# A change to a kernel

A Trainium2 kernel in raw Bass. Each change is traced through the code before it is run; then its result is given, and at the end why.

## The inputs

From the reference program:

~~~python
D_MODEL = 1024
BATCH = 1
SEQ = 256
DEPTH = 1
GRID_W = 64
D_MIX = D_MODEL
EPS = 1e-6
CONV_W = 256
CONV_K = 3
NA_HEADS = 4
NA_DH = 64
NA_W = NA_HEADS * NA_DH
NA_KH = 8
NA_KW = 16
GDN_HEADS = 4
GDN_DK = 128
GDN_DV = 128
GDN_W = GDN_HEADS * GDN_DV
GDN_CONV_K = 3
GDN_CHUNK = 64
GDN_QKV = 2 * GDN_HEADS * GDN_DK + GDN_W
IN_SPLITS = (CONV_W, CONV_W, CONV_W, NA_W, NA_W, NA_W, GDN_QKV, GDN_W, 2 * GDN_HEADS, 2 * GDN_HEADS)
D_IN = 3 * CONV_W + 3 * NA_W + GDN_QKV + GDN_W + 4 * GDN_HEADS
N_GROUPS = 4
EXPERTS_PER_GROUP = 8
N_EXPERTS = N_GROUPS * EXPERTS_PER_GROUP
TOP_K = 2
D_EXPERT = 512
MOE_BLOCK = 256
GLA_HEADS = 4
GLA_DK = 64
GLA_DV = 128
GLA_RANK = 16
GLA_TAU = 16.0
GLA_CHUNK = 64
MOBA_HEADS = 8
MOBA_HD = 64
MOBA_BLOCK = 256
MOBA_TOPK = 3
MOBA_QCHUNK = 64
ROPE_THETA = 10000.0
MIX_WIDTH = GLA_HEADS * GLA_DV + MOBA_HEADS * MOBA_HD
IN_WIDTH = sum(IN_SPLITS_2)
PEER_HEADS = 8
PEER_NKEYS = 128
PEER_N = PEER_NKEYS * PEER_NKEYS
PEER_QDIM = 256
def setup_inputs(seed=0):
    out = dict(first_inputs(seed))
    for name, value in second_inputs(seed + 1).items():
        if name != "x":
            out[name + "_2"] = value
    return out
def setup_inputs(seed=0):
    import zlib
    import numpy as np
    out = dict(_drawn_inputs(seed))
    spreads = {}
    factors = {'norm_mix_w': 4.188,
     'norm_ffn_w': 3.7,
     'na_rpb': 7.917,
     'gdn_a_log': 2.82,
     'gdn_norm_w': 8.0,
     'router_group_b': 8.0,
     'router_expert_b': 28.648,
     'norm1_w_2': 3.247,
     'gla_b_alpha_2': 3.115,
     'gla_out_norm_w_2': 6.069,
     'moba_q_norm_w_2': 8.0,
     'moba_k_norm_w_2': 8.0,
     'mix_scale_2': 16.398,
     'norm2_w_2': 64.0,
     'peer_w_query_2': 3.62,
     'peer_subkeys_2': 3.635,
     'peer_u_2': 4.283,
     'peer_v_2': 3.717}
    for name, (base, spread) in spreads.items():
        noise = np.random.default_rng([zlib.crc32(name.encode()), seed]).standard_normal(out[name].shape)
        drawn = base * np.exp(spread * noise) if base else spread * noise
        out[name] = __import__('jax').numpy.asarray(drawn.astype(out[name].dtype))
    for name, factor in factors.items():
        out[name] = (out[name] * factor).astype(out[name].dtype)
    return out
~~~

## The kernel

This version passes the check below. Parts that the changes do not touch are left out, as marked.

~~~python
from contextlib import ExitStack
import numpy as np
import concourse.bass as bass
from concourse import mybir
F32 = mybir.dt.float32
U32 = mybir.dt.uint32
ALU = mybir.AluOpType
ACT = mybir.ActivationFunctionType
AX = mybir.AxisListType
P = 128
T = 256
TT = T // P
D = 1024
# ... lines 14 to 19 left out
ROW_W, N_ROWS = 64, T // 64
# ... lines 21 to 25 left out
N_EXP, N_GRP, EPG = 32, 4, 8
# ... lines 27 to 33 left out
RING = 6
# ... lines 35 to 78 left out
def window_bias(rpb):
    tok = np.arange(T)
    row, col = tok // ROW_W, tok % ROW_W
# ... lines 82 to 89 left out
def head_jobs():
    jobs = [("xT0", 4, "D"), ("xT1", 5, "D"), ("xT2", 6, "A"), ("xT3", 7, "A"), ("ada0", 0, "D"), ("ada2", 1, "D"),
# ... lines 92 to 140 left out
    add("ad7", "A")
    add("bc6", "D")
    add("uB0", "A")
    add("uB1", "A")
# ... lines 145 to 147 left out
    jobs += [("yT0", 4, "A"), ("yT1", 5, "A")]
    return jobs
# ... lines 150 to 159 left out
HEAD_TILES = ([("ada", n, f"ada{n}", n) for n in (0, 2)] + [("in", 4, "k1", 4)]
# ... lines 161 to 168 left out
class Jobs:
    def __init__(self, jobs, ops=(), banks=8):
        self.banks = banks
        self.names = [name for name, _ in jobs]
        self.engine = dict(jobs)
        self.at = {name: i for i, (name, _) in enumerate(jobs)}
        self.ops = dict(ops)
        assert len(self.at) == len(jobs)
    def bank(self, name):
        return self.at[name] % self.banks
# ... lines 179 to 183 left out
    def before(self, name):
        return self.names[self.at[name] - self.banks] if self.at[name] >= self.banks else None
def expert_jobs():
    jobs = [("g00", "D"), ("g01", "D")]
    for p in range(PAIRS):
        jobs += [(f"a{p}", "A"), (f"b{p}", "D")]
        if p < PAIRS - 1:
            jobs += [(f"g{p + 1}0", "D"), (f"g{p + 1}1", "D")]
        jobs.append((f"at{p}", "D"))
        if p:
            jobs += [(f"sc{p - 1}{n}", "D") for n in range(4)]
        jobs.append((f"pt{p}", "D"))
        jobs += [(f"y{p}0", "D"), (f"y{p}1", "D")]
    return jobs + [(f"sc{PAIRS - 1}{n}", "D") for n in range(4)]
LATE_QUERIES = ((0, 2), (1, 0), (1, 1), (1, 2), (0, 3), (1, 3))
STEPS = 5
def block2_jobs():
    def some(eng, *names):
        return [(name, eng) for name in names]
    jobs = some("A", "nT00") + some("D", "nT01") + some("A", "pq0", "pk0") + some("D", "sr0", "gr0", "gqk0")
    jobs += some("A", "nT10") + some("D", "nT11") + some("A", "pv0", "al0", "gvv0") + some("D", "qT0", "kT0")
    jobs += some("A", "ggt0") + some("D", "s00", "s01", "s02", "s03") + some("A", "pq1", "pk1") + some("D", "sr1")
# ... lines 206 to 215 stand in the diff
MID = Jobs([("w00", "D"), ("w01", "D"), ("w10", "D"), ("w11", "D"), ("h00", "A"), ("h01", "D"), ("h10", "A"),
            ("h11", "D"), ("lg", "D"), ("rk", "D")], ops=[("rk", 2)])
BLK2 = Jobs(block2_jobs(), ops=[(f"{n}{t}", 2) for n in ("pq", "pk", "al") for t in range(TT)]
            + [(f"go{t}{p}", 3) for t in range(TT) for p in range(2)] + [(f"s1{g}", 2) for g in range(4)]
            + [(f"{n}T{t}0", 4) for n in "nx" for t in range(TT)], banks=6)
# ... lines 221 to 241 stand in the diff
            + [(i, 1) for i in range(n - 8, n)])
PICKS = batches(16 * TT * PH)
UV_PLAN = uv_plan(16 * TT * PH)
UV_TURN = [sum(UV_PLAN[m][0] == UV_PLAN[i][0] for m in range(i + 1)) for i in range(len(UV_PLAN))]
B2_LAST = ("pq1", "pk1", "gqk1", "pv1", "gvv1", "ggt1")
PAIRS = N_EXP // 2
# ... lines 248 to 255 left out
    def wait(self, more=0):
# ... lines 257 to 259 left out
def two_blocks(nc, io):
    ctx = ExitStack()
    with ctx:
        def sb(name, shape, dt=F32):
            return ctx.enter_context(nc.sbuf_tensor(name, shape, dt))
        def sem(name):
            return ctx.enter_context(nc.semaphore(name))
        ring = sb("ring", [P, RING, 4096])
        x = sb("x", [P, TT, D])
        hT = sb("hT", [P, KC, T])
        mod = sb("mod", [P, 4, D])
# ... lines 271 to 275 left out
        work = sb("work", [P, WORK])
# ... lines 277 to 279 left out
        def W(at, *shape):
            n = 1
            for s in shape:
                n *= s
            assert at + n <= WORK
            v = work[:, at:at + n]
            if len(shape) == 2:
                v = v.rearrange("p (a b) -> p a b", a=shape[0])
            if len(shape) == 3:
                v = v.rearrange("p (a b c) -> p a b c", a=shape[0], b=shape[1])
            return v
# ... lines 291 to 306 left out
        part = W(7712, 2, 512)
# ... lines 308 to 334 left out
        act_d = W(8960, 4, T)
# ... lines 336 to 348 left out
        elm = R(TT, N_EXP)
# ... lines 350 to 375 left out
        kst = W(14336, TT, LH, LDK)
        st = [None] + [W(14848 + 256 * c, LH // 2, LDV) for c in range(3)]
        sc = [W(4096, AH, P), W(4096, AH, T)]
        pT = [W(1024, AH, P), W(2048, AH, 2, P)]
        qT = [W(0, AH // 2, P), hT[:, 0:AH // 2, P:T]]
        kT = mod[:, 1, :].rearrange("p (b n) -> p b n", n=T)
        subT = mod[:, 2:4, :].rearrange("p a (c n) -> p (a c) n", n=PK)
        qp = [[W(9216, 4, P), W(8192, 4, P), W(6656, 4, P), W(6656, 4, P)],
              [W(7168, 4, P), W(6656, 4, P), W(7168, 4, P), W(7168, 4, P)]]
        scores = [[W(7168 if g == 0 else 4096 + 512 * g, 4, PK) for g in range(4)], [W(2048 + 512 * g, 4, PK) for g in range(4)]]
        NG = PH // 2
        N_ROUTE, N_STEP = TT * NG, TT * PH
        cand = W(10240, 2, 16, 16)
        oh = W(10752, 2, 16, 16)
        sv = W(11264, 4, 16)
# ... lines 391 to 399 left out
        gates = W(11680, N_ROUTE, 2, 16)
# ... lines 401 to 446 left out
        ps = [ctx.enter_context(nc.psum_tensor(f"ps{i}", [P, 512], F32)) for i in range(8)]
        landed = [sem(f"landed{i}") for i in range(RING)]
        w_used = sem("w_used")
# ... lines 450 to 465 left out
        head_landed = [sem(f"head_landed{i}") for i in range(RING)]
# ... lines 467 to 514 left out
        s_done = sem("s_done")
        s_free = sem("s_free")
# ... lines 517 to 531 left out
        b2 = sem("b2")
        b2_d = sem("b2_d")
        b2_a = sem("b2_a")
# ... lines 535 to 538 left out
        tok_ready = sem("tok_ready")
# ... lines 540 to 551 left out
        uv_landed = [sem(f"uv_landed{i}") for i in range(UV_PLACES)]
# ... lines 553 to 561 left out
        N_HEAD = len(HEAD_TILES) + 2
        N_MOE = 3 * N_EXP
        tiles2 = [io["w_in_2"][n, :, :] for n in range(6)]
        tiles2 += [io["w_out_2"][n, :, :] for n in range(2)]
        tiles2 += [io["peer_w_query"][n, :, :] for n in range(4)]
# ... lines 567 to 573 stand in the diff
                return uv_own[place - 12]
            return ring[:, (3 + place // 2) % RING, place % 2 * 2 * D:place % 2 * 2 * D + 2 * D]
        def u_row(i):
            return uv_rows(i)[:, 0:D]
# ... lines 578 to 580 left out
        def _(sp):
# ... lines 582 to 586 left out
            def head_tile(i):
                kind, n, _, sl = HEAD_TILES[i]
                before = [k for k in range(i) if HEAD_TILES[k][3] == sl]
                if before:
                    sp.wait_ge(hd, HEAD_AT[HEAD_TILES[before[-1]][2]] + 1)
# ... lines 592 to 613 left out
            sp.dma_start(mod[:, :, :].rearrange("p a d -> p (a d)"), io["b_ada"][:, 2 * D:6 * D].to_broadcast([P, 4 * D]))\
# ... lines 615 to 617 left out
            for n in range(2):
                sp.wait_ge(hd, HEAD_AT[("ad5", "ad6")[n]] + 1)
                sp.dma_start(ring[:, (N_HEAD - 2 + n) % RING, :], io["w_out"][n, :, :]).then_inc(head_landed[1 + n], 16)
            def expert_tile(e, l, sl):
                v = io[("expert_w1", "expert_w3", "expert_w2")[l // 2]]
                sp.dma_start(ring[:, sl, :], v[e, :, :]).then_inc(landed[sl], 16)
            sp.wait_ge(hd, HEAD_AT["ad7"] + 1)
            expert_tile(1, 3, (N_HEAD + 3) % RING)
            sp.wait_ge(hd, HEAD_AT["oB1"] + 1)
            sp.wait_ge(gdn_done, 1)
            for l in range(3):
                expert_tile(l % 2, l, (N_HEAD + l) % RING)
            for l in range(4, 6):
                sp.wait_ge(w_used, l - 3)
                expert_tile(l % 2, l, (N_HEAD + l) % RING)
            with sp.Fori(1, N_EXP // 2) as i:
                for l in range(6):
                    sp.wait_ge(w_used, i * 6 + (l - 3))
                    expert_tile(i * 2 + l % 2, l, (N_HEAD + l) % RING)
            for i in range(len(tiles2)):
                n2 = N_HEAD + N_MOE + i
                if i < RING:
                    sp.wait_ge(w_used, N_MOE + i - 3)
                else:
                    sp.wait_ge(b2, BLK2.done(B2_LAST[i - RING]))
                sp.dma_start(ring[:, n2 % RING, :], tiles2[i]).then_inc(landed[n2 % RING], 16)
# ... lines 644 to 650 left out
        def _(act):
# ... lines 652 to 672 left out
            for g in (2, 3):
                act.activation(hT[:, 2 * g:2 * g + 2, :], halves(done(f"xT{g}")), ACT.Copy).then_inc(ev_a, 1)
# ... lines 675 to 708 left out
            act.sem_inc(gab_act, 1)
# ... lines 710 to 730 left out
            act.sem_inc(gab_act, 1)
# ... lines 732 to 756 left out
            def ada_row(i):
                act.activation(part[:, i % 2, :], done(f"ad{i}")[:, :], ACT.Copy).then_inc(ev_a, 1)
# ... lines 759 to 796 left out
            for t in range(TT):
                root(t)
                act.wait_ge(mid, MID.done(f"h{t}0"))
                act.activation(hT[:, 0:4, t * P:(t + 1) * P], heads_of(ps[MID.bank(f"h{t}0")]), ACT.Copy).then_inc(mid_a, 1)
# ... lines 801 to 805 left out
            many = act.value_load(flag[0:1, 0:1], min_val=0, max_val=1)
            with act.If(many == 0):
                for p in range(PAIRS):
# ... lines 809 to 811 left out
                    act.activation(sil, ps[FAST.bank(f"a{p}")][:, :], ACT.Silu).then_inc(f_a, 1)
            with act.Else():
                with act.Fori(0, N_EXP // 2) as i:
                    for u in range(2):
                        for c in range(2):
                            act.wait_ge(s_done, i * 16 + (8 * u + c + 1))
                            act.activation(sil_d[:, 2 * c:2 * c + 2, :],
                                           ps[c][:, :].rearrange("p (a b) -> p a b", a=2), ACT.Silu).then_inc(s_act, 1)
            def bdone(name):
                act.wait_ge(b2, BLK2.done(name))
# ... lines 822 to 845 left out
            def gla_log(t):
# ... lines 847 to 851 left out
                act.wait_ge(b2_a, BLK2.taken(f"al{t}"))
# ... lines 853 to 873 left out
            def gla_out(t):
# ... lines 875 to 881 left out
                act.wait_ge(b2_a, BLK2.taken(f"go{t}1"))
                act.activation(o_rs[:, 4 * t:4 * t + 4], o_ms[:, 4 * t:4 * t + 4], ACT.Sqrt, scale=1.0 / LDV,
                               bias=eps).then_inc(o_rt, 1)
            def query(t, g):
                move(qp[t][g], f"q{t}{g}", four)
            def key_scores(t, g):
                act.wait_ge(s2_ready, t + 1)
                move(scores[t][g], f"sc{t}{g}", four, scale=rstd[:, 4 + t:5 + t])
# ... lines 890 to 920 left out
            move(hT[:, 0:4, 0:P], "yT00", four)
            gla_exps(1)
            turned_in(1)
# ... lines 924 to 936 stand in the diff
                act.activation(gates_of, gates_of, ACT.Exp).then_inc(e_act, 1)
            def applied(first, last):
                for b, (i, size) in enumerate(PICKS):
                    if not first <= i < last:
                        continue
                    s, k0 = i // 16, i % 16
                    act.wait_ge(dotted, i + size)
                    act.activation(gel[:, s, k0:k0 + size], dots[:, s, k0:k0 + size], ACT.Gelu).then_inc(gelu_done, 1)
                    if i == 16:
                        exp_gates(gates[:, 1], 3)
                    if i % 32 == 12 and i > 32 and i // 32 + 1 < N_ROUTE:
                        exp_gates(gates[:, i // 32 + 1], i // 32 + 3)
                    act.wait_ge(w_ready, b + 1)
                    for k in range(k0, k0 + size):
                        if i + k - k0 > 3:
# ... lines 952 to 962 stand in the diff
                applied(at, turn)
                query(t, g)
                applied(turn, turn + 2)
                key_scores(t, g)
                at = turn + 2
            applied(at, 16 * N_STEP)
        @block.tensor
        def _(pe):
            j = [0]
            w = [0]
            head = [0]
            def hbank(name):
                assert HEAD[head[0]][0] == name, (HEAD[head[0]], name)
                before = head_before(name)
                if before:
                    evacuated(before)
                return ps[HEAD[head[0]][1]]
            def evacuated(name):
                pe.wait_ge(ev_d if HEAD[HEAD_AT[name]][2] == "D" else ev_a, head_evacuated(name))
            def hfull(ins):
                ins.then_inc(hd, 1)
                head[0] += 1
# ... lines 985 to 989 left out
            def head_empty(bank):
                evacuated([m for m, b, _ in HEAD if b == bank][-1])
            def mid_taken(name):
                pe.wait_ge(mid_d if MID.engine[name] == "D" else mid_a, MID.taken(name))
            def feature_major(b, at, wt, c0, n, last_of_tile=False):
                for k in range(KC):
                    last = pe.matmul(b[0:n, at:at + T], wt[:, k, c0:c0 + n], hT[:, k, :],
                                     start=(k == 0), stop=(k == KC - 1))
                return last
            def token_major(b, at, t, wt, c0, n):
                for k in range(KC):
                    last = pe.matmul(b[:, at:at + n], hT[:, k, t * P:(t + 1) * P], wt[:, k, c0:c0 + n],
                                     start=(k == 0), stop=(k == KC - 1))
                return last
            def condition(b, wt):
                for k in range(KC):
                    q = 32 * (k % 4)
                    last = pe.matmul(b[q:q + 32, :], cond_z[:, k, :], wt[:, k, :], start=(k < 4), stop=(k >= 4),
                                     tile_position=(0, q), skip_group_check=True)
                return last
            def warm(n, bank=3):
                for _ in range(n):
                    pe.matmul(ps[bank][:, 0:P], ident, ident, start=True, stop=True)
            pe.wait_ge(in_first, 16)
            pe.wait_ge(h_ready, 1)
            for g in range(4):
                b = hbank(f"xT{g}")
# ... lines 1017 to 1076 left out
            for name, n in (("q", 3), ("v", 5)):
                wt = head_tile("in", n)
# ... lines 1079 to 1084 left out
            wt = head_tile("in", 1)
# ... lines 1086 to 1096 left out
            wt = head_tile("in", 2)
# ... lines 1098 to 1117 left out
            for t in range(TT):
# ... lines 1119 to 1129 left out
                if t == 0:
                    wt = head_tile("in", 0)
# ... lines 1132 to 1135 left out
            wt = head_tile("in", 6)
# ... lines 1137 to 1259 left out
            for t in range(TT):
                for n in range(2):
                    head_empty(MID.bank(f"w{t}{n}"))
# ... lines 1263 to 1266 left out
            assert head[0] == len(HEAD)
# ... lines 1268 to 1271 left out
            for n in range(2):
                pe.wait_ge(mid, MID.done(f"w1{n}"))
                pe.sem_inc(w_used, 1)
            evacuated("bc7")
            pe.wait_ge(in_tail2, 16)
            mid_taken("w10")
            mid_taken("w00")
            for t in range(TT):
                pe.wait_ge(h_ready, 2 + t)
                for g in range(2):
                    b = ps[MID.bank(f"h{t}{g}")]
# ... lines 1283 to 1286 left out
                warm(8 if t == 0 else 3, MID.bank("w10"))
                mid_taken(f"h{t}0")
                mid_taken(f"h{t}1")
                last = token_major(ps[MID.bank("lg")], 36 * t, t, tail_w, 0, 36)
            last.then_inc(mid, 1)
            warm(20, MID.bank("w10"))
            pe.wait_ge(mid, MID.done("lg"))
            pe.sem_inc(tail_used, 1)
            pe.wait_ge(masks_ready, 1)
            mid_taken("w01")
            b = ps[MID.bank("rk")]
# ... lines 1298 to 1307 left out
            def fbank(name):
                assert FAST.at[name] == fj[0], name
                fj[0] += 1
                if FAST.before(name):
                    taken(FAST.before(name))
                return ps[FAST.bank(name)]
            def expert_tile(p, l, cols=512):
                m = 6 * p + l
                pe.wait_ge(landed[(N_HEAD + m) % RING], 16 * (m // RING + 1))
                return slot(N_HEAD + m, cols)
            def gathered(p):
                pe.wait_ge(p_ready, p + 1)
                for g in range(2):
                    b = fbank(f"g{p}{g}")
                    for c in range(4):
                        k = 4 * g + c
                        for t in range(TT):
                            last = pe.matmul(b[:, c * P:(c + 1) * P], h_tok[:, t, k * P:(k + 1) * P],
                                             pm[:, t, :], start=(t == 0), stop=(t == TT - 1))
# ... lines 1327 to 1337 stand in the diff
                    for k in range(KC):
                        for u in range(2):
                            last = pe.matmul(b[u * CAP:(u + 1) * CAP, :], xeT[:, k, u * CAP:(u + 1) * CAP], wt[u][:, k, :],
                                             start=(k == 0), stop=(k == KC - 1), skip_group_check=True)
                            if k == 0 and u == 0 and (l or p):
                                last.then_inc(w_used, 2)
                    last.then_inc(f_done, 1)
                def scattered(p):
                    taken(f"y{p}1")
                    for t in range(TT):
                        for n in range(2):
# ... lines 1349 to 1354 stand in the diff
                    first_layer(p, "b", 2)
                    if p < PAIRS - 1:
                        gathered(p + 1)
                    b = fbank(f"at{p}")
                    taken(f"b{p}")
                    for c in range(4):
                        last = pe.transpose(b[:, c * P:(c + 1) * P], act_p[:, c * P:(c + 1) * P], ident)
                        if c == 0 and p == PAIRS - 1:
                            last.then_inc(w_used, 2)
# ... lines 1364 to 1371 left out
                    for n in range(2):
                        b = fbank(f"y{p}{n}")
                        wt = [expert_tile(p, 4 + u, 1024) for u in range(2)]
                        for c in range(4):
                            for u in range(2):
                                last = pe.matmul(b[u * CAP:(u + 1) * CAP, :], actT[:, c, u * CAP:(u + 1) * CAP],
                                                 wt[u][:, c, n * 512:(n + 1) * 512],
                                                 start=(c == 0), stop=(c == 3), skip_group_check=True)
                        last.then_inc(f_done, 1)
                pe.wait_ge(f_done, FAST.done(f"y{PAIRS - 1}1"))
# ... lines 1382 to 1417 stand in the diff
            def bbank(name):
                assert BLK2.at[name] == bn[0], (BLK2.names[bn[0]], name)
                bn[0] += 1
                if BLK2.before(name):
                    btaken(BLK2.before(name))
                return ps[BLK2.bank(name)]
            def b2_tile(i):
                m = N_MOE + i
                pe.wait_ge(landed[(N_HEAD + m) % RING], 16 * (m // RING + 1))
                return slot(N_HEAD + m)
            def to_features(name, t, src):
                for g in range(2):
                    b = bbank(f"{name}{t}{g}")
                    for c in range(4):
                        k = 4 * g + c
                        last = pe.transpose(b[:, c * P:(c + 1) * P], src[:, t, k * P:(k + 1) * P], ident)
                    last.then_inc(b2, 1)
            def projected(name, t, i):
                b = bbank(f"{name}{t}")
                token_major(b, 0, t, b2_tile(i), 0, 512).then_inc(b2, 1)
            def features_of(t, b, at, wt, c0, n):
                for k in range(KC):
                    last = pe.matmul(b[0:n, at:at + P], wt[:, k, c0:c0 + n], hT[:, k, t * P:(t + 1) * P],
                                     start=(k == 0), stop=(k == KC - 1))
                return last
            def scale_row(t):
                b = bbank(f"sr{t}")
                pe.wait_ge(s_ready, t + 1)
                pe.transpose(b[:, 0:P], rstd[:, 2 + t:3 + t].to_broadcast([P, P]), ident).then_inc(b2, 1)
            def gla_features(t):
                b = bbank(f"gr{t}")
                features_of(t, b, 0, tail_w, 0, 16).then_inc(b2, 1)
                b = bbank(f"gqk{t}")
                wt = b2_tile(2)
                for c in range(4):
                    last = features_of(t, b, c * P, wt, c * P, P)
                last.then_inc(b2, 1)
            def gla_alpha(t):
                b = bbank(f"al{t}")
                btaken(f"gr{t}")
# ... lines 1458 to 1462 left out
            def turn_qk(t):
                pe.wait_ge(roped, t + 1)
                for i, name in enumerate(("qT", "kT")):
                    b = bbank(f"{name}{t}")
# ... lines 1467 to 1469 left out
            def moba_scores(t):
                kw = (t + 1) * P
                btaken(f"qT{t}")
                btaken(f"kT{t}")
                for g in range(4):
                    b = bbank(f"s{t}{g}")
# ... lines 1476 to 1481 left out
            def moba_turned(t):
                pe.wait_ge(a_exp, AH * (t + 1))
                heads_per = 4 // (t + 1)
                for g in range(AH // heads_per):
                    b = bbank(f"p{t}{g}")
# ... lines 1487 to 1491 left out
            def moba_values(t):
                b = bbank(f"o{t}")
                for g in range(2 * (t + 1)):
                    btaken(f"p{t}{g}")
                btaken(f"pv{t}")
# ... lines 1497 to 1502 left out
            def gla_keys(t):
                pe.wait_ge(gla_op, t + 1)
                for p in range(2):
                    b = bbank(f"kst{t}{p}")
# ... lines 1507 to 1510 left out
            def gla_scores(t):
                for p in range(2):
                    b = bbank(f"at{t}{p}")
# ... lines 1514 to 1517 left out
            def gla_state(c):
                b = bbank(f"st{c}")
                btaken(f"kst{c // 2}1")
                btaken(f"gvv{c // 2}")
# ... lines 1522 to 1527 left out
            def gla_values(t):
                btaken(f"at{t}1")
                btaken(f"st{2 * t}")
                if t == 0:
                    btaken("st1")
                for p in range(2):
                    b = bbank(f"go{t}{p}")
# ... lines 1535 to 1540 left out
                                                 start=False, stop=(c == 2 * t + 1))
                    last.then_inc(b2, 1)
            def out_projected(t, n):
                btaken(f"yT{t}0")
# ... lines 1545 to 1558 stand in the diff
                    query_part(t, g, c)
            def key_scores(t, g):
                b = bbank(f"sc{t}{g}")
                btaken(f"q{t}{g}")
                pe.wait_ge(in_sub, 16)
                for c in range(4):
                    last = pe.matmul(b[:, c * P:(c + 1) * P], qp[t][g][:, c, :], subT[:, 4 * g + c, :],
                                     start=True, stop=True)
                last.then_inc(b2, 1)
            def values(first, last_):
                for i in range(first, last_):
                    t = i // (16 * PH)
                    if i == 16 * PH:
                        btaken("sc13")
                    pe.wait_ge(diag_ready, i + 1)
                    for n in range(2):
                        last = pe.matmul(ps[V_BANK[t] + n][:, :], diag[:, i % 4, :], v_row(i)[:, n * 512:(n + 1) * 512],
# ... lines 1576 to 1581 left out
            to_features("nT", 0, x)
            btaken("nT00")
            btaken("nT01")
# ... lines 1585 to 1589 left out
            to_features("nT", 1, x)
# ... lines 1591 to 1596 left out
            btaken("nT10")
            btaken("nT11")
# ... lines 1599 to 1613 left out
            pe.wait_ge(tok_ready, 1)
            to_features("yT", 0, y2)
            turn_qk(1)
            out_projected(0, 0)
            out_projected(0, 1)
            pe.wait_ge(tok_ready, 2)
            to_features("xT", 0, x)
# ... lines 1621 to 1642 stand in the diff
                    values(at, max(at, 2 * (STEPS * j + c + 1)))
                    at = max(at, 2 * (STEPS * j + c + 1))
                    if c < 4:
                        query_part(t, g, c)
                    else:
                        key_scores(t, g)
            assert bn[0] == len(BLK2.names)
            values(at, 16 * N_STEP)
        @block.gpsimd
        def _(pool):
# ... lines 1653 to 1687 left out
            pool.dma_start(mod[:, 0, :], io["norm2_w"].to_broadcast([P, D])).then_inc(in_nw3, 16)
# ... lines 1689 to 1701 left out
            for t in range(TT):
                pool.wait_ge(b2_a, BLK2.taken(f"ggt{t}"))
                pool.wait_ge(mix_scaled, 1)
                pool.tensor_tensor(ggate[:, t, :], ggate[:, t, :], nw[:, 0:512], ALU.mult).then_inc(gm_ready, 1)
            for i in range(16 * N_STEP):
# ... lines 1707 to 1710 left out
                if job == "row":
                    pool.wait_ge(row_used, 1)
                elif job:
                    pool.wait_ge(b2, BLK2.done(job))
                else:
                    pool.wait_ge(v_free, freed)
                pool.sem_inc(gathers, 1)
# ... lines 1718 to 1722 left out
        def _(dve):
# ... lines 1724 to 1732 left out
            def post(s):
                sync()
                dve.sem_inc(s, 1)
# ... lines 1736 to 1770 left out
            def b4(b):
                return b[:, :].rearrange("p (a b) -> p a b", a=4)
# ... lines 1773 to 1985 left out
            for d in range(2):
# ... lines 1987 to 1989 left out
                if d == 0:
                    dve.sem_inc(gdn_done, 1)
# ... lines 1992 to 2019 left out
            def mjob(name):
                dve.wait_ge(mid, MID.done(name))
# ... lines 2022 to 2056 left out
            dve.sem_inc(x1_ready, 1)
            features_in1(0)
            x1_norm(1)
            dve.sem_inc(nw_used, 1)
# ... lines 2061 to 2129 left out
            def selection(p):
# ... lines 2131 to 2139 left out
                dve.sem_inc(p_ready, 1)
            selection(0)
            many = dve.value_load(flag[0:1, 0:1], min_val=0, max_val=1)
# ... lines 2143 to 2184 left out
            with dve.Else():
                dve.sem_inc(s_free, 8)
# ... lines 2187 to 2193 left out
                with dve.Fori(0, N_EXP // 2) as i:
                    own.at(i * per + first)
                    f(dve.tensor_copy(g4[:, :, 0:2], G[:, :, bass.ds(i * 2, 2)]))
                    for u in range(2):
                        for c in range(2):
                            dve.wait_ge(s_act, i * 4 + (2 * u + c + 1))
                            dve.sem_inc(s_free, 1)
                        for c in range(2):
                            dve.wait_ge(s_done, i * 16 + (8 * u + 2 + c + 1))
# ... lines 2203 to 2205 left out
                            dve.sem_inc(s_free, 1)
                        for t in range(TT):
                            for n2 in range(2):
                                jb = 8 * u + 4 + 2 * t + n2
                                dve.wait_ge(s_done, i * 16 + (jb + 1))
# ... lines 2211 to 2214 left out
                                dve.sem_inc(s_free, 1)
# ... lines 2216 to 2224 left out
            dve.sem_inc(moe_done, 1)
# ... lines 2226 to 2229 left out
            def bjob(name):
                assert b_mine[bt[0]] == name, (b_mine[bt[0]], name)
                dve.wait_ge(b2, BLK2.done(name))
                return ps[BLK2.bank(name)]
            def btook(ins):
                ins.then_inc(b2_d, 1)
                bd[0] += 1
                bops[0] += 1
                if bops[0] == BLK2.ops.get(b_mine[bt[0]], 1):
                    bt[0] += 1
                    bops[0] = 0
# ... lines 2241 to 2243 left out
            def bpost(s):
                bsync()
                dve.sem_inc(s, 1)
# ... lines 2247 to 2274 left out
            def residual(t):
                dve.wait_ge(b2, BLK2.done(f"nT{t}1"))
                o(dve.scalar_tensor_tensor(x[:, t, :], x[:, t, :], rstd[:, t:t + 1], nw[:, :], ALU.mult, ALU.mult))
            def moba_sums(t):
                dve.wait_ge(b2_a, BLK2.taken(f"pk{t}"))
# ... lines 2280 to 2404 left out
            def features_in(name, t, g):
                b = bjob(f"{name}{t}{g}")
                btook(dve.tensor_copy(hT[:, 4 * g:4 * g + 4, t * P:(t + 1) * P], b4(b)))
            def scaled_in(name, t, cols):
                b = bjob(f"{name}{t}1")
                dve.wait_ge(cols_ready, 1)
                btook(dve.tensor_tensor(hT[:, 4:8, t * P:(t + 1) * P], b4(b), bc(cols[:, 4:8].unsqueeze(2), [P, 4, P]),
                                        ALU.mult))
            def out_added(t, n2):
                b = bjob(f"wo{t}{n2}")
                xs = x[:, t, n2 * 512:(n2 + 1) * 512]
                btook(dve.tensor_tensor(xs, xs, b[:, :], ALU.add))
                if n2:
                    bpost(tok_ready)
            def query_scale(t):
                rooted(4 + t)
                dve.sem_inc(s2_ready, 1)
            def query_norm(t):
                dve.wait_ge(in_nw3, 16)
                o(dve.scalar_tensor_tensor(h_tok[:, t, :], x[:, t, :], rstd[:, 4 + t:5 + t], mod[:, 0, :],
                                           ALU.mult, ALU.mult))
            def turned_p(t, g):
                b = bjob(f"p{t}{g}")
                if t == 0:
                    btook(dve.tensor_copy(pT[0][:, 4 * g:4 * g + 4, :], b4(b)))
                else:
                    btook(dve.tensor_copy(pT[1][:, 2 * g:2 * g + 2, :, :],
# ... lines 2432 to 2451 left out
            dve.sem_inc(nw_used, 1)
# ... lines 2453 to 2471 left out
            out_added(0, 1)
            scaled_in("xT", 0, cols2)
            squares(0, 4)
# ... lines 2475 to 2480 stand in the diff
                hs = range(2) if head is None else (head,)
                rows = range(2 * hs[0], 2 * hs[-1] + 2)
                hh = slice(hs[0], hs[-1] + 1)
# ... lines 2484 to 2490 left out
                if part == 0:
                    if r:
                        dve.wait_ge(b2_a, BLK2.taken(f"sc{t}{g}"))
                    for i in rows:
                        o(dve.max(sv[:, i, 0:8], src(i)))
                if part == 1:
                    for i in rows:
                        o(dve.max_index(si[:, i, 0:8], sv[:, i, 0:8], src(i)))
                if part == 2:
                    for i in rows:
                        o(dve.match_replace(src(i), sv[:, i, 0:8], src(i), NEG))
                if part == 3:
                    for i in rows:
                        o(dve.max(sv[:, i, 8:16], src(i)))
                if part == 4:
                    for i in rows:
                        o(dve.max_index(si[:, i, 8:16], sv[:, i, 8:16], src(i)))
                if part == 5:
# ... lines 2509 to 2512 left out
                if part == 6:
                    for h in hs:
                        o(dve.max(tv[:, h, 0:8], flat(h)))
                if part == 7:
                    for h in hs:
                        o(dve.max_index(ti[:, h, 0:8], tv[:, h, 0:8], flat(h)))
                if part == 8:
                    for h in hs:
                        o(dve.match_replace(flat(h), tv[:, h, 0:8], flat(h), NEG))
                if part == 9:
                    for h in hs:
                        o(dve.max(tv[:, h, 8:16], flat(h)))
                if part == 10:
                    for h in hs:
                        o(dve.max_index(ti[:, h, 8:16], tv[:, h, 8:16], flat(h)))
                if part == 11:
                    o(dve.tensor_scalar(tj[:, hh, :], ti[:, hh, :], 15, None, ALU.bitwise_and))
                    o(dve.tensor_tensor(gates[:, r, hh, :], tv[:, hh, :], bc(tv[:, hh, 0:1], [P, nh, 16]), ALU.subtract))
                    post(e_in)
                if part == 12:
                    o(dve.tensor_scalar(ti[:, hh, :], ti[:, hh, :], 4, None, ALU.logical_shift_right))
                    o(dve.tensor_copy(tjf[:, hh, :], tj[:, hh, :]))
                if part == 13:
                    o(dve.tensor_copy(tif[:, hh, :], ti[:, hh, :]))
                if part in (14, 17):
                    pos = tif if part == 14 else tjf
# ... lines 2539 to 2541 left out
                if part in (15, 18):
                    for h in hs:
                        o(dve.tensor_tensor(oh[:, h, :, :], oh[:, h, :, :],
                                            bc(sif[:, 2 * h + (part == 18), :].unsqueeze(1), [P, 16, 16]), ALU.mult))
                if part in (16, 19):
                    dst = e0 if part == 16 else e1
                    o(dve.tensor_reduce(dst[:, hh, :].rearrange("p a b -> p (a b)"),
                                        oh3[:, 16 * hs[0]:16 * hs[0] + 16 * nh, :], AX.X, ALU.add))
                if part == 20:
                    o(dve.scalar_tensor_tensor(e0[:, hh, :], e0[:, hh, :], float(PK), e1[:, hh, :], ALU.mult, ALU.add))
                if part == 21:
                    o(dve.tensor_copy(idx[:, 2 * r + hs[0]:2 * r + hs[-1] + 1, :], e0[:, hh, :]))
                    sync()
                    dve.sem_inc(idx_ready, nh)
                if part == 22:
                    dve.wait_ge(e_act, r + 2 if head is None else head + 1)
                    o(dve.tensor_reduce(gsum[:, hh], gates[:, r, hh, :], AX.X, ALU.add))
                if part == 23:
                    o(dve.reciprocal(gsum[:, hh], gsum[:, hh]))
                if part == 24:
                    o(dve.tensor_tensor(gates[:, r, hh, :], gates[:, r, hh, :], bc(gsum[:, hh].unsqueeze(2), [P, nh, 16]),
                                        ALU.mult))
            PARTS = 25
# ... lines 2565 to 2569 left out
            def weights(b):
# ... lines 2571 to 2574 left out
                dve.tensor_tensor(w_cur[:, s, k:k + size], gel[:, s, k:k + size],
                                  gates[:, s // 2, s % 2, k:k + size], ALU.mult).then_inc(w_ready, 1)
            def result(t):
                for n2 in range(2):
# ... lines 2579 to 2583 left out
                    o(dve.tensor_tensor(xs, xs, ps[V_BANK[t] + n2][:, :], ALU.add))
                    post(p_taken)
            def routes(r, first, last, head=None):
                for part in range(first, last):
                    route(r, part, head)
            bsync()
            routes(0, 0, 2, 0)
            gla_masked(1)
# ... lines 2592 to 2606 stand in the diff
                post(row_used)
            n_picks = 16 * N_STEP
            weights_after = {}
# ... lines 2610 to 2624 stand in the diff
                    bsync()
                    assert bt[0] == len(b_mine)
# ... lines 2627 to 2633 stand in the diff
                        route(r, part, head)
                elif i >= 32:
                    r, part = i // 32 + 1, i % 32
                    if r < N_ROUTE and part < PARTS:
                        route(r, part)
# ... lines 2639 to 2641 left out
def kernel(**inputs):
# ... lines 2643 to 2646 left out
    arrays = {
# ... lines 2648 to 2666 left out
        "expert_w1": by_partition(f["expert_w1"][0]).reshape(N_EXP, P, 4096),
        "expert_w3": by_partition(f["expert_w3"][0]).reshape(N_EXP, P, 4096),
        "expert_w2": by_partition(f["expert_w2"][0]).reshape(N_EXP, P, 4096),
# ... lines 2670 to 2697 left out
~~~

## The check

Each version is built for the chip and then run in the instruction-level simulator with its race detector on. The run must end, and the outputs must be finite and agree with the reference within bounds. A version can fail by a data race, a semaphore race, a deadlock, NaN or inf, wrong values, a read of memory that it has not written, or a refusal by the build. The simulator fills memory that was never written with NaN and refuses most reads of bytes that still belong to an earlier tile.

## Change 1, to the kernel above

~~~diff
--- before.py
+++ after.py
@@ -206,10 +206,10 @@
     jobs += some("A", "kst00", "kst01") + some("D", "at00", "at01", "p00") + some("A", "p01") + some("D", "gr1", "gqk1")
     jobs += some("D", "st0", "st1", "o0") + some("A", "pv1", "al1", "go00", "go01", "gvv1", "ggt1", "yT00")
     jobs += some("D", "yT01") + some("A", "qT1", "kT1") + some("D", "wo00", "wo01") + some("A", "xT00")
-    jobs += some("D", "xT01", "s10", "s11", "s12", "s13") + some("A", "q00", "kst10", "kst11")
+    jobs += some("D", "xT01", "s10", "s11", "s12", "s13", "q00") + some("A", "kst10", "kst11")
     jobs += some("D", "sc00", "at10", "at11", "p10") + some("A", "p11") + some("D", "p12") + some("A", "p13")
-    jobs += some("D", "st2", "o1") + some("A", "go10", "go11", "q01", "sc01", "yT10")
-    jobs += some("D", "yT11", "wo10", "wo11") + some("A", "xT10") + some("D", "xT11")
+    jobs += some("D", "st2", "o1") + some("A", "go10", "go11", "yT10") + some("D", "yT11", "wo10", "wo11")
+    jobs += some("A", "q01", "sc01", "xT10") + some("D", "xT11")
     for t, g in LATE_QUERIES:
         jobs += some("A", f"q{t}{g}", f"sc{t}{g}")
     return jobs
@@ -221,21 +221,23 @@
 V_BANK = (6, 0)
 def uv_plan(n):
     done = {q: 2 * (STEPS * j + 4) for j, q in enumerate(LATE_QUERIES)}
-    steps = [("q00", (13,)), ("go11", (12,)), ("yT10", (14,)), ("wo10", (0, 1)), 2, ("wo11", (2, 3)), ("row", (15,))]
+    steps = [("q00", (13,)), ("o1", (16,)), ("go11", (12,)), ("yT10", (14,)), ("wo10", (0, 1)), 2, ("wo11", (2, 3)), 5,
+             ("row", (15,))]
     for i in range(4):
         steps += [done[(1, i)], (f"q1{i}", (4 + 2 * i, 5 + 2 * i))]
     steps.append(n)
     plan, v = [], 0
     for step in steps:
         if isinstance(step, int):
-            for i in range(v, min(step, n - UV_PLACES)):
-                plan.append((plan[i][0], None, i + 1))
+            for i in range(v, step):
+                if len(plan) < n and (plan[i][0] != 16 or i < 2):
+                    plan.append((plan[i][0], None, i + 1))
             v = step
         else:
             plan += [(place, step[0], 0) for place in step[1]]
     assert len(plan) == n
     return plan
-UV_PLACES = 16
+UV_PLACES = 17
 EARLY = 64
 def batches(n):
     return ([(i, 2) for i in range(0, EARLY, 2)] + [(i, BATCH) for i in range(EARLY, n - 8, BATCH)]
@@ -567,7 +569,7 @@
         def slot(i, cols=512):
             return ring[:, i % RING, :].rearrange("p (k n) -> p k n", n=cols)
         uv_own = [W(13312, 2 * D), consts[:, C_UINC:C_UINC + 2 * D], W(7680, 2 * D),
-                  mod[:, 0:2, :].rearrange("p a d -> p (a d)")]
+                  mod[:, 0:2, :].rearrange("p a d -> p (a d)"), W(2048, 2 * D)]
         def uv_rows(i):
             place = UV_PLAN[i][0]
             if place >= 12:
@@ -924,13 +926,10 @@
             features_in("xT", 0, cols2)
             root(4)
             moba_exps(1)
-            query(0, 0)
             states_in(1)
             for g in (1, 3):
                 move(pT[1][:, 2 * g:2 * g + 2, :, :], f"p1{g}", lambda b: b[:, :].rearrange("p (a k n) -> p a k n", a=2, k=2))
             gla_out(1)
-            query(0, 1)
-            key_scores(0, 1)
             move(hT[:, 0:4, P:T], "yT10", four)
             def exp_gates(gates_of, turn):
                 act.wait_ge(e_in, turn)
@@ -952,11 +951,14 @@
                             act.wait_ge(v_free, i + k - k0 - 3)
                         act.activation(diag[:, k % 4, :], ident, ACT.Copy,
                                        scale=w_cur[:, s, k:k + 1]).then_inc(diag_ready, 1)
-            for h in range(2):
-                exp_gates(gates[:, 0, h, :], h + 1)
-            applied(0, 4)
+            exp_gates(gates[:, 0, 0, :], 1)
+            applied(0, 2)
+            query(0, 1)
+            key_scores(0, 1)
             root(5)
             features_in("xT", 1, cols2)
+            exp_gates(gates[:, 0, 1, :], 2)
+            applied(2, 4)
             at = 4
             for j, (t, g) in enumerate(LATE_QUERIES):
                 turn = 2 * (STEPS * j + 4)
@@ -1327,11 +1329,40 @@
                             if p and k == 0 and t == 0:
                                 last.then_inc(w_used, 2)
                     last.then_inc(f_done, 1)
-            warm(10, MID.bank("w10"))
-            gathered(0)
+            warm(6, MID.bank("w10"))
             pe.wait_ge(flag_ready, 1)
             many = pe.value_load(flag[0:1, 0:1], min_val=0, max_val=1)
-            with pe.If(many == 0):
+            with pe.If(many == 1):
+                with pe.Fori(0, N_EXP // 2) as i:
+                    for u in range(2):
+                        for r in range(2):
+                            wi = N_HEAD + 2 * r + u
+                            pe.wait_ge(landed[wi % RING], i * 16 + 16 * ((wi - N_HEAD) // RING + 1))
+                            wt = slot(wi)
+                            for c2 in range(2):
+                                jb = 8 * u + 2 * r + c2
+                                pe.wait_ge(s_free, i * 16 + (jb + 1))
+                                b = ps[jb % 8]
+                                for c in range(2):
+                                    last = feature_major(b, c * T, wt, (2 * c2 + c) * P, P)
+                                last.then_inc(s_done, 1)
+                        wi = N_HEAD + 4 + u
+                        pe.wait_ge(landed[wi % RING], i * 16 + 16 * ((wi - N_HEAD) // RING + 1))
+                        wt = slot(wi, 1024)
+                        pe.wait_ge(s_free, i * 16 + (8 * u + 4 + 8))
+                        for t in range(TT):
+                            for n in range(2):
+                                jb = 8 * u + 4 + 2 * t + n
+                                pe.wait_ge(s_free, i * 16 + (jb + 1))
+                                for c in range(4):
+                                    last = pe.matmul(ps[jb % 8][:, :], act_d[:, c, t * P:(t + 1) * P],
+                                                     wt[:, c, n * 512:(n + 1) * 512], start=(c == 0), stop=(c == 3))
+                                last.then_inc(s_done, 1)
+                        if u:
+                            pe.wait_ge(s_done, i * 16 + (jb + 1))
+                            pe.sem_inc(w_used, 6)
+                pe.wait_ge(s_free, 8 + 8 * N_EXP)
+            with pe.Else():
                 def first_layer(p, name, l):
                     b = fbank(f"{name}{p}")
                     wt = [expert_tile(p, l + u) for u in range(2)]
@@ -1349,6 +1380,8 @@
                             b = fbank(f"sc{p}{2 * t + n}")
                             pe.matmul(b[:, :], pgT[:, t, :], y_sb[:, n * 512:(n + 1) * 512],
                                       start=True, stop=True).then_inc(f_done, 1)
+                warm(4, MID.bank("w10"))
+                gathered(0)
                 for p in range(PAIRS):
                     taken(f"g{p}1")
                     first_layer(p, "a", 0)
@@ -1382,36 +1415,6 @@
                 pe.sem_inc(w_used, 2)
                 scattered(PAIRS - 1)
                 taken(f"sc{PAIRS - 1}3")
-            with pe.Else():
-                with pe.Fori(0, N_EXP // 2) as i:
-                    for u in range(2):
-                        for r in range(2):
-                            wi = N_HEAD + 2 * r + u
-                            pe.wait_ge(landed[wi % RING], i * 16 + 16 * ((wi - N_HEAD) // RING + 1))
-                            wt = slot(wi)
-                            for c2 in range(2):
-                                jb = 8 * u + 2 * r + c2
-                                pe.wait_ge(s_free, i * 16 + (jb + 1))
-                                b = ps[jb % 8]
-                                for c in range(2):
-                                    last = feature_major(b, c * T, wt, (2 * c2 + c) * P, P)
-                                last.then_inc(s_done, 1)
-                        wi = N_HEAD + 4 + u
-                        pe.wait_ge(landed[wi % RING], i * 16 + 16 * ((wi - N_HEAD) // RING + 1))
-                        wt = slot(wi, 1024)
-                        pe.wait_ge(s_free, i * 16 + (8 * u + 4 + 8))
-                        for t in range(TT):
-                            for n in range(2):
-                                jb = 8 * u + 4 + 2 * t + n
-                                pe.wait_ge(s_free, i * 16 + (jb + 1))
-                                for c in range(4):
-                                    last = pe.matmul(ps[jb % 8][:, :], act_d[:, c, t * P:(t + 1) * P],
-                                                     wt[:, c, n * 512:(n + 1) * 512], start=(c == 0), stop=(c == 3))
-                                last.then_inc(s_done, 1)
-                        if u:
-                            pe.wait_ge(s_done, i * 16 + (jb + 1))
-                            pe.sem_inc(w_used, 6)
-                pe.wait_ge(s_free, 8 + 8 * N_EXP)
             bn = [0]
             def btaken(name):
                 pe.wait_ge(b2_d if BLK2.engine[name] == "D" else b2_a, BLK2.taken(name))
@@ -1545,14 +1548,15 @@
                 btaken(f"yT{t}1")
                 b = bbank(f"wo{t}{n}")
                 token_major(b, 0, t, b2_tile(6 + n), 0, 512).then_inc(b2, 1)
-            qbank = {}
             def query_part(t, g, c):
+                name = f"q{t}{g}"
                 if c == 0:
-                    qbank[t, g] = bbank(f"q{t}{g}")
+                    btaken(BLK2.before(name))
                     btaken(f"xT{t}0")
                     btaken(f"xT{t}1")
-                last = features_of(t, qbank[t, g], c * P, b2_tile(8 + g), c * P, P)
+                last = features_of(t, ps[BLK2.bank(name)], c * P, b2_tile(8 + g), c * P, P)
                 if c == 3:
+                    bbank(name)
                     last.then_inc(b2, 1)
             def query(t, g):
                 for c in range(4):
@@ -1621,22 +1625,29 @@
             moba_scores(1)
             query(0, 0)
             gla_keys(1)
+            warm(4, V_BANK[0] + 1)
             key_scores(0, 0)
             gla_scores(1)
+            warm(6, V_BANK[0] + 1)
             moba_turned(1)
             gla_state(2)
+            warm(6, V_BANK[0] + 1)
             moba_values(1)
             gla_values(1)
-            query(0, 1)
-            key_scores(0, 1)
+            query_part(0, 1, 0)
+            query_part(0, 1, 1)
             pe.wait_ge(tok_ready, 3)
             to_features("yT", 1, y2)
+            warm(4, V_BANK[0] + 1)
             out_projected(1, 0)
             values(0, 2)
             out_projected(1, 1)
+            query_part(0, 1, 2)
+            query_part(0, 1, 3)
+            pe.wait_ge(tok_ready, 4)
+            key_scores(0, 1)
+            to_features("xT", 1, x)
             values(2, 4)
-            pe.wait_ge(tok_ready, 4)
-            to_features("xT", 1, x)
             at = 4
             for j, (t, g) in enumerate(LATE_QUERIES):
                 for c in range(STEPS):
@@ -2475,6 +2486,7 @@
             moba_scores(1)
             query_scale(0)
             query_norm(0)
+            btook(dve.tensor_copy(qp[0][0], b4(bjob("q00"))))
             btook(dve.tensor_scalar(scores[0][0], b4(bjob("sc00")), rstd[:, 4:5], None, ALU.mult))
             def route(r, part, head=None):
                 t, g = r // NG, r % NG
@@ -2592,15 +2604,16 @@
             routes(0, 2, 5, 0)
             turned_p(1, 0)
             turned_p(1, 2)
-            routes(0, 5, 11, 0)
+            routes(0, 5, 8, 0)
             gla_state(2)
+            routes(0, 8, 22, 0)
             moba_out(1)
-            routes(0, 11, 22, 0)
+            routes(0, 0, 3, 1)
             gla_out(1)
-            routes(0, 0, 5, 1)
+            routes(0, 3, 5, 1)
             features_in("yT", 1, 1)
+            routes(0, 5, 8, 1)
             routes(0, 22, PARTS, 0)
-            routes(0, 5, 12, 1)
             def row_normed():
                 query_scale(1)
                 query_norm(1)
@@ -2610,15 +2623,15 @@
             for b, (i, size) in enumerate(PICKS):
                 e_ = i if size == 1 else i + size if size == 2 else min(i + size + 1, n_picks - 8)
                 weights_after.setdefault(e_, []).append(b)
-            first_parts = [(0, part, 1) for part in range(12, PARTS)]
+            first_parts = [(0, part, 1) for part in range(8, PARTS)]
             next_parts = [(1, part, None) for part in range(PARTS)]
             for i in range(n_picks):
                 dot(i)
                 for b in weights_after.get(i, ()):
                     weights(b)
-                if i == 2:
+                if i == 1:
                     out_added(1, 0)
-                if i == 4:
+                if i == 3:
                     out_added(1, 1)
                     squares(1, 5)
                     scaled_in("xT", 1, cols2)
@@ -2627,7 +2640,7 @@
                 if i == 6:
                     row_normed()
                 if i < 7:
-                    for r, part, head in first_parts[2 * i:2 * i + 2]:
+                    for r, part, head in first_parts[3 * i:3 * i + 3]:
                         route(r, part, head)
                 elif i < 24:
                     for r, part, head in next_parts[(i - 7) * 3 // 2:(i - 6) * 3 // 2]:
~~~

### Trace

1. The diff, hunk by hunk.
 - block2_jobs: q00 moves to the D engine; q01 and sc01 move from after go11 to after wo11.
 - uv_plan: new place 16, released by o1; one extra step `5`; entries for place 16 are limited. UV_PLACES is 17.
 - uv_own: a fifth buffer, `W(2048, 2 * D)`.
 - ACT: query(0,0) removed; query(0,1) and key_scores(0,1) move after applied(0,2); the second gate exp is later.
 - PE: warms changed, gathered(0) moved into the fast branch, the If and Else swapped.
 - PE query_part: bbank is called at c == 3 and the bank is named directly. q01 is split around yT1 and wo1; sc01 now follows the wait for tok_ready 4.
 - DVE: q00 copied into qp[0][0]; route parts, out_added(1,n) and first_parts reordered.

2. Job order against banks (6 banks). The new tail is go10, go11, yT10, yT11, wo10, wo11, q01, sc01, xT10, xT11. Six before q01 is go10, before sc01 go11, before xT10 yT10. query_part at c=0 does `btaken(BLK2.before(name))`, so go10 has been evacuated before q01's bank is written. The jobs issued between parts 1 and 2 (yT10 to wo11) take the other five banks. At c=3, `bbank(name)` asserts that bn is at q01, which holds after wo11. This closes.

3. Does the DVE order match the job order? s10 to s13, then q00, then sc00: `btook(dve.tensor_copy(qp[0][0], b4(bjob("q00"))))` stands directly before the sc00 line. PE key_scores(0,0) does `btaken("q00")`, now on b2_d. VectorE may read PSUM and write SBUF as F32. Closed.

4. PE If/Else. The condition becomes `many == 1` with the bodies exchanged; value_load bounds the flag to 0 to 1. gathered(0) waits p_ready and no longer runs in the slow branch. The DVE evacuation lines of g00 are left out; ACT consumes FAST jobs inside its `many == 0` branch, consistent with the move. The warms on ps[7] (V_BANK[0]+1) come before values(0,...), outside the six-bank rotation. No fault shown.

5. uv_plan by hand. Entries (place, release): 0:(13,q00), 1:(16,o1), 2:(12,go11), 3:(14,yT10), 4 and 5:(0,1 on wo10). Step 2 adds 6:(13, v_free 1) and 7:(16, v_free 2). Then 8, 9:(2,3 on wo11); step 5 adds 10:(12, 3), 11:(14, 4), 12:(0, 5); 13:(15,row). Step 18 starts at i=5: 14:(1, 6), 15:(13, 7); i=7 is skipped because its place is 16 and i is not below 2. So place 16 serves picks 1 and 7 only. On the last trips `len(plan) < n` stops the list, so the length assertion can hold.

6. Is place 16 free when used? W(2048, 2048) covers columns 2048 to 4095. pT[1] = W(2048, AH, 2, P) covers the same with AH = 8; its reader is moba_values(1), whose increment is o1, the release. scores[1][g] = W(2048 + 512*g, ...) comes back with key_scores(1,0), at turn 18. ACT's write follows sc10, which PE issues after values up to 20, so after pick 7 was read by dot and matmul. The new buffer closes.

7. Does moving q01 disturb an old place? Place 14 is `uv_own[2]` = W(7680, 2048), columns 7680 to 9727: u row 7680 to 8703, v row 8704 to 9727. qp[0][1] is `W(8192, 4, P)`, columns 8192 to 8703, inside the u row. Previously q01 and sc01 preceded yT10 in PE order, so the place-14 release on yT10 meant that sc01 had read qp[0][1]; the Trainium skill's TensorE page says that matmuls start and complete in program order. Now yT10 comes first.

8. New order on each side. The gather of pick 3 is issued by pool after `pool.wait_ge(b2, BLK2.done(job))` with job yT10. The gather writes 7680 to 9727 and dot(3) on DVE reads 7680 to 8703. ACT, after applied(0,2), runs `move(qp[t][g], f"q{t}{g}", four)` for (0,1), writing 8192 to 8703. Does anything make that move wait for dot(3) or the landing?

9. What the move can be ordered after. applied(0,2) waits `dotted` 2 and `w_ready` 1. Batch 0 is (0,2), so e_ = 2 and weights(0) follows dot(2). PE then runs `values(0, 2)`, out_projected(1,1) and q01 parts 2 and 3, whose increment the move awaits. This chain reaches dot(2), not dot(3). Pick 2 lies in place 12 with its own landed semaphore; its landing says nothing of pick 3, since the skill's DMA page says that nothing orders DMAs across the 16 engines and that only the completion semaphore shows landing. The b2 count of q01 includes yT10, so it orders only the gather's release.

10. Does tok_ready close it? `pe.wait_ge(tok_ready, 4)` stands after query_part(0,1,3) and before key_scores(0,1). The fourth increment is out_added(1,1) at i == 3, after dot(3). So PE's read of qp[0][1] in sc01 comes after dot(3), but the ACT write needs only q01, issued before that wait. ACT's write is therefore unordered with both gather 3's write and dot(3)'s read. If gather 3 lands late, it overwrites the query; if dot(3) is late, it reads query values as part of u. move's body is left out, but its uses show a job wait, an evacuation and an increment, not a wait on landing or dotted.

11. Other buffers. qp[0][0] at 9216 to 9727 is also inside place 14, but sc00 still precedes yT10. scores[0][0] at 7168 to 7679 ends just below; scores[0][1] at 4608 to 5119 lies outside both places.

12. Deadlock. wo11 on PE needs diag_ready 2, hence dot(2) and weights(0). Of PE's jobs, DVE waits in the pick loop before that directly only for wo10 (i=1), issued before values(0,2). out_added(1,1) at i=3 waits wo11; scaled_in xT11 follows tok_ready 4, posted by DVE itself. Part 22 of head 1 sits at index 14 of first_parts, so i=4; ACT reaches its exp after root(5) and xT10, both fed by i=3. e_in 2 comes from part 11 at i=1. No cycle.

13. Weighing. Banks, the job order, the new place 16 and the waits close. Place 14 does not: its release yT10 no longer follows sc01, so gather 3 and dot(3) share columns 8192 to 8703 with ACT's write of qp[0][1], with no path between them. The unordered pair exists on every schedule, even one whose timing leaves the values right. The forecast is a data race in SBUF, with wrong values as the lesser possibility.

Verdict before the run: it fails with a data race (chance of passing: 6 in 100).

### Result

The version failed with a data race.

~~~text
RaceCondition: Single-core race (core 0)
WRITE(work) without proper synchronization with prior op WRITE(work) that updates uv_landed14 to 16, but this WRITE only waited on uv_landed14 >= 0. The prior op is SDMA packets on SWDGE queue 0 (qPoolDynamic) engines 0,1,2,3,4,5,6,7,8,9,10,11,12,13,14,15 (#19 on engine 0).
Prior Instruction I-6430 :  PL DMACopy out=[dt.float32@work_set+7680:[[15664, 128], [1, 2048]]] in=[dt.float32@peer_uv_d_set:[[2048, 16384], [1, 2048]], dt.uint32@work_set+11939:[[15664, 128], [1, 1]], R[Pool_last_index_6428]] queue=qPoolDynamic mode=Copy oob_is_err=True cce_op=AluOpType.bypass single_packet=False ant_dge_precooked=False  update:S[uv_landed14]+=16
Current Instruction I-702 : ACT Activation wait:S[b2]>=70 out=[dt.float32@work_set+8192:[[15664, 128], [1, 512]]] in=[dt.float32@ps3_set:[[512, 128], [1, 512]], 0, 1, 0] func=ActivationFunctionType.Copy  update:S[b2_a]++1
~~~

## Trying a fix

Steps 7 to 10 found it: gather I-6430 fills 7680 to 9727 through uv_landed14; I-702, the qp[0][1] move at 8192, waits only on b2. Place 14 must wait for sc01, and stand after wo11 in the plan, because sc01 needs dot(3).

~~~diff
--- before.py
+++ after.py
@@ -222,5 +222,5 @@
 def uv_plan(n):
     done = {q: 2 * (STEPS * j + 4) for j, q in enumerate(LATE_QUERIES)}
-    steps = [("q00", (13,)), ("o1", (16,)), ("go11", (12,)), ("yT10", (14,)), ("wo10", (0, 1)), 2, ("wo11", (2, 3)), 5,
+    steps = [("q00", (13,)), ("o1", (16,)), ("go11", (12,)), ("wo10", (0, 1)), 2, ("wo11", (2, 3)), ("sc01", (14,)), 5,
              ("row", (15,))]
     for i in range(4):
~~~

The move is counted by sc01's wait on q01, and sc01's b2 increment now precedes the gather into place 14. Picks 3 and 4 take places 0 and 1 on wo10, 5 and 6 reuse 13 and 16, 7 and 8 follow wo11, and 9 takes place 14. Dots 0 to 3 need nothing behind sc01, so no cycle appears. Place 16 ends with pick 6. A later race hidden by the first remains the main risk. Chance of passing: 83 in 100.

The patched version passed the check.

The run confirms this order in the simulator; on a chip it was not run. The patch cures the fault and keeps the moved q01, giving up pick 3's early fill: place 14 first serves pick 9. "stand after wo11" overstates: sc01 needs only dots 0 to 3, so place 14 may serve any pick from 4 on; as pick 3 it would deadlock. "must wait for sc01" is also too strict: the qp[0][1] move could wait for dot(3) instead, provided that dot, whose body is left out, waits for the landing.

## Why change 1 failed

A buffer's release must follow every earlier use of a tensor laid over it, and a later use must follow the landing and the last read of the rows that it overwrites. Before the change, q01 and sc01 preceded yT10 on the tensor queue, so yT10's completion implied that the query had been read. By the Trainium skill's DMA page, only the full completion increment shows landing. On a chip a late gather could overwrite the query, or the move spoil the u row; neither was run.

The trace in hindsight. The forecast was right, by the real cause; steps 7 to 10 decided it.

Step 2 is false in "take the other five banks": the jobs between parts 1 and 2 are yT10, yT11, wo10 and wo11, four banks. Its conclusion stands.

Step 10 rested on move's left-out body; the message settles the wait on b2. The clash with dot(3) is not named by the message and rests on dot's left-out body, so it is likely. Step 4 rested on left-out evacuation lines.

To carry over. When a job is moved behind the job whose completion releases a gather buffer, compare the moved job's own column range with that buffer. A release that once implied the job's last read may now come before its first write.
